# Decode key-page loading: odd latent groups moved from Pool gathers to SP page DMAs, rotary rows all gathered on Pool, ring of 18 slots

A Trainium2 kernel in raw Bass, reviewed for correctness before it was run.

## The reference

~~~python
import jax, jax.numpy as jnp
from jax import lax
import numpy as np
D_MODEL = 1024
BATCH = 1
SEQ = 1024
DEPTH = 1
DEC_BATCH = 8
DEC_SEQ = 8
PAST_LEN = 4096
PAGE_SIZE = 128
MLA_HEADS = 8
NOPE_DIM = 64
ROPE_DIM = 32
V_DIM = 64
Q_LORA = 384
KV_LORA = 256
MLA_WIDTH = MLA_HEADS * V_DIM
MLA_SCALE = (NOPE_DIM + ROPE_DIM) ** -0.5
ROPE_THETA = 10000.0
Q_BLOCK = 128
CONV_DIM = D_MODEL // 2
CONV_WIDTH = 3
MEM_LEN = 256
X_HEADS = 4
X_HEAD_DIM = 128
X_WIDTH = X_HEADS * X_HEAD_DIM
X_SCALE = X_HEAD_DIM ** -0.5
N_BRANCH = 3
NORM_EPS = 1e-6
DEEPNORM_ALPHA = (2 * DEPTH) ** 0.25
DEEPNORM_BETA = (8 * DEPTH) ** -0.25
NEG_INF = -1e30
SPLIT_SIZES = (Q_LORA, KV_LORA, ROPE_DIM, MLA_WIDTH,
               CONV_DIM, CONV_DIM, CONV_DIM, CONV_DIM,
               X_WIDTH, X_WIDTH, N_BRANCH * D_MODEL)
IN_COLS = int(sum(SPLIT_SIZES))
SPLIT_POINTS = tuple(int(v) for v in np.cumsum(SPLIT_SIZES)[:-1])
kernel_name = "hybrid_mla_shortconv_memxattn_step"
def _rms_norm(x, g):
    xf = x.astype(jnp.float32)
    y = xf * lax.rsqrt(jnp.mean(xf * xf, axis=-1, keepdims=True) + NORM_EPS)
    return (y * g.astype(jnp.float32)).astype(x.dtype)
def _layer_norm(x, g, b):
    xf = x.astype(jnp.float32)
    mu = jnp.mean(xf, axis=-1, keepdims=True)
    var = jnp.mean(jnp.square(xf - mu), axis=-1, keepdims=True)
    y = (xf - mu) * lax.rsqrt(var + NORM_EPS)
    return (y * g.astype(jnp.float32) + b.astype(jnp.float32)).astype(x.dtype)
def _rope(x, pos):
    half = ROPE_DIM // 2
    inv_freq = ROPE_THETA ** (-jnp.arange(half, dtype=jnp.float32) * (2.0 / ROPE_DIM))
    ang = pos.astype(jnp.float32)[:, None] * inv_freq[None, :]
    shape = (ang.shape[0],) + (1,) * (x.ndim - 3) + (half,)
    cos = jnp.cos(ang).reshape(shape)
    sin = jnp.sin(ang).reshape(shape)
    xf = x.astype(jnp.float32)
    x1, x2 = xf[..., :half], xf[..., half:]
    return jnp.concatenate([x1 * cos - x2 * sin, x1 * sin + x2 * cos], axis=-1).astype(x.dtype)
def _project(h, pos, w_in, q_norm_g, kv_norm_g, w_uq, w_uk):
    b, s, _ = h.shape
    (c_q, c_kv, k_r, z_mla, conv_b, conv_c, conv_h, z_conv,
     q_x, z_x, gates) = jnp.split(h @ w_in, SPLIT_POINTS, axis=-1)
    q = (_rms_norm(c_q, q_norm_g) @ w_uq).reshape(b, s, MLA_HEADS, NOPE_DIM + ROPE_DIM)
    q_lat = jnp.einsum("bshn,chn->bshc", q[..., :NOPE_DIM], w_uk)
    q_rope = _rope(q[..., NOPE_DIM:], pos)
    c_kv = _rms_norm(c_kv, kv_norm_g)
    k_r = _rope(k_r, pos)
    pre = conv_c * conv_h
    q_x = q_x.reshape(b, s, X_HEADS, X_HEAD_DIM)
    return q_lat, q_rope, c_kv, k_r, z_mla, conv_b, pre, z_conv, q_x, z_x, gates
def _latent_attention(q_lat, q_rope, ckv, kr, q_pos, k_pos):
    scores = (jnp.einsum("bqhc,btc->bhqt", q_lat, ckv)
              + jnp.einsum("bqhr,btr->bhqt", q_rope, kr)).astype(jnp.float32) * MLA_SCALE
    mask = k_pos[None, :] <= q_pos[:, None]
    scores = jnp.where(mask, scores, NEG_INF)
    p = jax.nn.softmax(scores, axis=-1).astype(ckv.dtype)
    return jnp.einsum("bhqt,btc->bqhc", p, ckv)
def _mla_prompt(q_lat, q_rope, c_kv, k_r, w_uv):
    b, s = q_lat.shape[:2]
    nb = s // Q_BLOCK
    pos = jnp.arange(s, dtype=jnp.int32)
    def to_blocks(t):
        return jnp.moveaxis(t.reshape((b, nb, Q_BLOCK) + t.shape[2:]), 1, 0)
    def one_block(args):
        ql, qr, qp = args
        return _latent_attention(ql, qr, c_kv, k_r, qp, pos)
    o = lax.map(one_block, (to_blocks(q_lat), to_blocks(q_rope), pos.reshape(nb, Q_BLOCK)))
    o = jnp.moveaxis(o, 0, 1).reshape(b, s, MLA_HEADS, KV_LORA)
    return jnp.einsum("bshc,chv->bshv", o, w_uv).reshape(b, s, MLA_WIDTH)
def _mla_sample(q_lat, q_rope, c_kv_new, k_r_new, cache_ckv, cache_kr, layer, page_table, w_uv):
    b, s = q_lat.shape[:2]
    past = page_table.shape[1] * PAGE_SIZE
    k_pos = jnp.arange(past + s, dtype=jnp.int32)
    q_pos = past + jnp.arange(s, dtype=jnp.int32)
    def one_seq(args):
        pt, ql, qr, cn, kn = args
        ckv = jnp.concatenate([cache_ckv[layer, pt].reshape(past, KV_LORA), cn], axis=0)
        kr = jnp.concatenate([cache_kr[layer, pt].reshape(past, ROPE_DIM), kn], axis=0)
        return _latent_attention(ql[None], qr[None], ckv[None], kr[None], q_pos, k_pos)[0]
    o = lax.map(one_seq, (page_table, q_lat, q_rope, c_kv_new, k_r_new))
    return jnp.einsum("bshc,chv->bshv", o, w_uv).reshape(b, s, MLA_WIDTH)
def _short_conv(pre, prev, conv_w):
    s = pre.shape[1]
    full = jnp.concatenate([prev, pre], axis=1)
    out = sum(conv_w[k] * full[:, k:k + s] for k in range(CONV_WIDTH))
    return out, full[:, -(CONV_WIDTH - 1):]
def _mem_kv(mem, w_mk, w_mv):
    b, m, _ = mem.shape
    return ((mem @ w_mk).reshape(b, m, X_HEADS, X_HEAD_DIM),
            (mem @ w_mv).reshape(b, m, X_HEADS, X_HEAD_DIM))
def _cross_attention(q_x, mem_k, mem_v):
    b, s = q_x.shape[:2]
    scores = jnp.einsum("bshd,bmhd->bhsm", q_x, mem_k).astype(jnp.float32) * X_SCALE
    p = jax.nn.softmax(scores, axis=-1).astype(mem_v.dtype)
    return jnp.einsum("bhsm,bmhd->bshd", p, mem_v).reshape(b, s, X_WIDTH)
def _merge(h, y_mla, z_mla, y_conv, z_conv, y_x, z_x, gates,
           w_p_mla, w_p_conv, w_p_x, w_o, ln_g, ln_b):
    b, s, d = h.shape
    g = jax.nn.sigmoid(gates.astype(jnp.float32)).astype(h.dtype).reshape(b, s, N_BRANCH, d)
    m = (g[:, :, 0] * ((y_mla * jax.nn.silu(z_mla)) @ w_p_mla)
         + g[:, :, 1] * ((y_conv * jax.nn.silu(z_conv)) @ w_p_conv)
         + g[:, :, 2] * ((y_x * jax.nn.silu(z_x)) @ w_p_x))
    return _layer_norm(DEEPNORM_ALPHA * h + m @ w_o, ln_g, ln_b)
def setup_inputs(seed: int = 0) -> dict:
    key = jax.random.key(seed)
    ks = iter(jax.random.split(key, 32))
    def nrm(shape, scale=1.0):
        return jax.random.normal(next(ks), shape, jnp.float32) * scale
    n_pages = PAST_LEN // PAGE_SIZE
    n_used = DEC_BATCH * n_pages
    n_pool = n_used + n_used // 4
    page_table = jax.random.permutation(next(ks), n_pool)[:n_used].reshape(DEC_BATCH, n_pages).astype(jnp.int32)
    L = DEPTH
    return {
        "x_prompt": nrm((BATCH, SEQ, D_MODEL)),
        "x_sample": nrm((DEC_BATCH, DEC_SEQ, D_MODEL)),
        "mem_prompt": nrm((BATCH, MEM_LEN, D_MODEL)),
        "cache_ckv": nrm((L, n_pool, PAGE_SIZE, KV_LORA)),
        "cache_kr": nrm((L, n_pool, PAGE_SIZE, ROPE_DIM)),
        "cache_conv": nrm((L, DEC_BATCH, CONV_WIDTH - 1, CONV_DIM)),
        "cache_mem_k": nrm((L, DEC_BATCH, MEM_LEN, X_HEADS, X_HEAD_DIM)),
        "cache_mem_v": nrm((L, DEC_BATCH, MEM_LEN, X_HEADS, X_HEAD_DIM)),
        "page_table": page_table,
        "w_in": nrm((L, D_MODEL, IN_COLS), D_MODEL ** -0.5),
        "q_norm_g": 1.0 + nrm((L, Q_LORA), 0.01),
        "kv_norm_g": 1.0 + nrm((L, KV_LORA), 0.01),
        "w_uq": nrm((L, Q_LORA, MLA_HEADS * (NOPE_DIM + ROPE_DIM)), Q_LORA ** -0.5),
        "w_uk": nrm((L, KV_LORA, MLA_HEADS, NOPE_DIM), KV_LORA ** -0.5),
        "w_uv": nrm((L, KV_LORA, MLA_HEADS, V_DIM), KV_LORA ** -0.5),
        "conv_w": nrm((L, CONV_WIDTH, CONV_DIM), CONV_WIDTH ** -0.5),
        "w_mk": nrm((L, D_MODEL, X_WIDTH), D_MODEL ** -0.5),
        "w_mv": nrm((L, D_MODEL, X_WIDTH), D_MODEL ** -0.5),
        "w_p_mla": nrm((L, MLA_WIDTH, D_MODEL), MLA_WIDTH ** -0.5),
        "w_p_conv": nrm((L, CONV_DIM, D_MODEL), CONV_DIM ** -0.5),
        "w_p_x": nrm((L, X_WIDTH, D_MODEL), X_WIDTH ** -0.5),
        "w_o": nrm((L, D_MODEL, D_MODEL), DEEPNORM_BETA * D_MODEL ** -0.5),
        "ln_g": 1.0 + nrm((L, D_MODEL), 0.01),
        "ln_b": nrm((L, D_MODEL), 0.01),
    }
def reference(x_prompt, x_sample, mem_prompt, cache_ckv, cache_kr, cache_conv, cache_mem_k,
              cache_mem_v, page_table, w_in, q_norm_g, kv_norm_g, w_uq, w_uk, w_uv, conv_w,
              w_mk, w_mv, w_p_mla, w_p_conv, w_p_x, w_o, ln_g, ln_b):
    pos_p = jnp.arange(x_prompt.shape[1], dtype=jnp.float32)
    pos_s = PAST_LEN + jnp.arange(x_sample.shape[1], dtype=jnp.float32)
    hp, hs = x_prompt, x_sample
    ckv_p, kr_p, conv_p, memk_p, memv_p, ckv_s, kr_s, conv_s = [], [], [], [], [], [], [], []
    for l in range(DEPTH):
        (q_lat, q_rope, c_kv, k_r, z_mla, conv_b, pre, z_conv,
         q_x, z_x, gates) = _project(hp, pos_p, w_in[l], q_norm_g[l], kv_norm_g[l], w_uq[l], w_uk[l])
        y_mla = _mla_prompt(q_lat, q_rope, c_kv, k_r, w_uv[l])
        zero_prev = jnp.zeros((hp.shape[0], CONV_WIDTH - 1, CONV_DIM), pre.dtype)
        conv_out, conv_state = _short_conv(pre, zero_prev, conv_w[l])
        mem_k, mem_v = _mem_kv(mem_prompt, w_mk[l], w_mv[l])
        y_x = _cross_attention(q_x, mem_k, mem_v)
        hp = _merge(hp, y_mla, z_mla, conv_b * conv_out, z_conv, y_x, z_x, gates,
                    w_p_mla[l], w_p_conv[l], w_p_x[l], w_o[l], ln_g[l], ln_b[l])
        ckv_p.append(c_kv); kr_p.append(k_r); conv_p.append(conv_state)
        memk_p.append(mem_k); memv_p.append(mem_v)
        (q_lat, q_rope, c_kv, k_r, z_mla, conv_b, pre, z_conv,
         q_x, z_x, gates) = _project(hs, pos_s, w_in[l], q_norm_g[l], kv_norm_g[l], w_uq[l], w_uk[l])
        y_mla = _mla_sample(q_lat, q_rope, c_kv, k_r, cache_ckv, cache_kr, l, page_table, w_uv[l])
        conv_out, conv_state = _short_conv(pre, cache_conv[l], conv_w[l])
        y_x = _cross_attention(q_x, cache_mem_k[l], cache_mem_v[l])
        hs = _merge(hs, y_mla, z_mla, conv_b * conv_out, z_conv, y_x, z_x, gates,
                    w_p_mla[l], w_p_conv[l], w_p_x[l], w_o[l], ln_g[l], ln_b[l])
        ckv_s.append(c_kv); kr_s.append(k_r); conv_s.append(conv_state)
    return (hp, hs,
            jnp.stack(ckv_p), jnp.stack(kr_p), jnp.stack(conv_p),
            jnp.stack(memk_p), jnp.stack(memv_p),
            jnp.stack(ckv_s), jnp.stack(kr_s), jnp.stack(conv_s))
_drawn_inputs = setup_inputs
def setup_inputs(seed=0):
    import zlib
    import numpy as np
    out = dict(_drawn_inputs(seed))
    spreads = {}
    factors = {'cache_ckv': 8.0,
     'cache_kr': 8.0,
     'cache_mem_k': 4.407,
     'cache_mem_v': 3.513,
     'q_norm_g': 8.0,
     'kv_norm_g': 5.642,
     'w_uq': 3.374,
     'w_uk': 3.754,
     'w_p_x': 3.294,
     'ln_g': 5.643,
     'ln_b': 5.817}
    for name, (base, spread) in spreads.items():
        noise = np.random.default_rng([zlib.crc32(name.encode()), seed]).standard_normal(out[name].shape)
        drawn = base * np.exp(spread * noise) if base else spread * noise
        out[name] = __import__('jax').numpy.asarray(drawn.astype(out[name].dtype))
    for name, factor in factors.items():
        out[name] = (out[name] * factor).astype(out[name].dtype)
    return out
~~~

## The kernel before

This version passed the check below.

Parts that the change does not touch are left out, as marked.

~~~python
from contextlib import ExitStack
import numpy as np
import concourse.bass as bass
from concourse import mybir
F32 = mybir.dt.float32
F32R = mybir.dt.float32r
I32 = mybir.dt.int32
ALU = mybir.AluOpType
ACT = mybir.ActivationFunctionType
AX = mybir.AxisListType.X
P = 128
BANK = 512
TOP = 229344
D = 1024
KT = D // P
SEQ, DECB, DECS, MEM = 1024, 8, 8, 256
CONV_W = 3
NS = DECB * DECS
T = SEQ + NS
NPT = SEQ // P
NT = NPT + 1
PAST, PAGE = 4096, 128
NPAGES = PAST // PAGE
H, NOPE, ROPE, VD = 8, 64, 32, 64
QK = NOPE + ROPE
HALF = ROPE // 2
QL, KVL = 384, 256
QT, CT = QL // P, KVL // P
MLAW, CONVD, XH, XD = H * VD, D // 2, 4, 128
XW = XH * XD
LAT = QL + KVL + ROPE
MLA_SCALE = float(QK) ** -0.5
X_SCALE = float(XD) ** -0.5
EPS = 1e-6
ALPHA = 2.0 ** 0.25
NEG = -1e30
C_ZM = LAT
C_B = C_ZM + MLAW
C_C = C_B + CONVD
C_H = C_C + CONVD
C_ZC = C_H + CONVD
C_QX = C_ZC + CONVD
C_ZX = C_QX + XW
C_G = C_ZX + XW
KV_EARLY, KV_MID, DEC_SPACE = 2, 3, 61088
PIECES = [(0, 384), (384, 352), (736, 352)]
NP = len(PIECES)
# ... lines 48 to 51 left out
class Map:
    def __init__(self, nc, at):
        self.nc, self.at = nc, at
    def __call__(self, name, shape, dt=F32):
        n = 4
        for s in shape[1:]:
            n *= s
        t = self.nc.alloc_sbuf_tensor_at(name, shape, dt, offset=self.at)
        self.at += (n + 31) // 32 * 32
        return t
def project_latents(nc, ps, a, k, at):
    m = Map(nc, k["low"])
    xs, junk = m("p1_xs", [P, 2, D]), m("p1_junk", [P, QL])
    W = LAT + XW
    m = Map(nc, k["high"])
    RAW, CUT = 7, 256
    wr = m("p1_wr", [P, RAW, LAT])
    NW = 2 * KT
# ... lines 70 to 330 left out
HEAD_PARTS = (2, 0, 3, 1)
def make_qkv(nc, ps, a, k, at):
# ... lines 333 to 345 left out
    LAST = NPT
# ... lines 347 to 536 left out
BLOCKS = [3, 0, 2, 1]
def prompt_attention(nc, ps, a, k, at):
# ... lines 539 to 543 left out
    PR, PT, LAG = 8, 4, 3
    QB = 2 * P
# ... lines 546 to 552 left out
    NB = len(blocks)
    units = [(h, 2 * j + e) for h, j in blocks for e in range(2)]
    NU = len(units)
# ... lines 556 to 559 left out
    PAIRS = [[((0, 0), (0, 1)), ((0, 2), (0, 3))], [((1, 0), (2, 0))], [((2, 1), (2, 2))], [((3, 0), (3, 1))]]
# ... lines 561 to 566 left out
    ring = []
    for g in range(NB + LAG):
        ring += chunks(g - LAG)[:2] + turns(g) + chunks(g - LAG)[2:]
    place = {r: p for p, r in enumerate(ring)}
    chunk_no = {r: c for c, r in enumerate([r for r in ring if r[0] == "chunk"])}
# ... lines 572 to 578 left out
    with ExitStack() as c:
# ... lines 580 to 606 left out
        def _(pe):
# ... lines 608 to 659 left out
            behind = []
            for g in range(NB + LAG):
                if g < NB:
                    scores(2 * g)
                if not pairs(g - LAG):
                    scores(2 * g + 1)
                    for item in turns(g):
                        turn(item)
                for x, pair in enumerate(pairs(g - LAG)):
                    for item in pair:
                        turn_probs(item)
# ... lines 671 to 681 left out
        def _(act):
# ... lines 683 to 704 left out
            def keep_low(g):
# ... lines 706 to 709 left out
                nc.scalar.activation(low[:, g % 2, q0:QB], ps[VD:2 * VD, 6 + g % 2, q0:QB], ACT.Copy).then_inc(low_done, 1)
            for g in range(NB + LAG + 1):
                mine = [item for item in chunks(g - LAG) if chunk_no[item] % 2 == 0]
                if 1 <= g <= NB:
                    exp(2 * g - 1)
# ... lines 715 to 720 left out
                for item in mine[1:]:
                    keep(item)
                if g > LAG:
                    keep_low(g - LAG - 1)
        @block.vector
        def _(dve):
# ... lines 727 to 749 left out
            def join(g):
                h, j = blocks[g]
                q0 = 0 if j else P
                out = k["y_mla"][(h % 2) * VD:(h % 2 + 1) * VD, h // 2, j * QB:(j + 1) * QB]
                dve.wait_ge(low_done, g + 1)
                if q0:
                    dve.tensor_copy(out[:, 0:q0], ps[0:VD, 6 + g % 2, 0:q0])
                dve.tensor_tensor(out[:, q0:QB], ps[0:VD, 6 + g % 2, q0:QB], low[:, g % 2, q0:QB],
                                  ALU.add).then_inc(y_done, 1)
            for g in range(NB + LAG + 1):
                mine = [item for item in chunks(g - LAG) if chunk_no[item] % 2 == 1]
                if 1 <= g <= NB:
                    recip(2 * g - 2)
                if g < NB:
                    row_max(2 * g)
                for item in mine[:1]:
                    keep(item)
                if 1 <= g <= NB:
                    recip(2 * g - 1)
                if g < NB:
                    row_max(2 * g + 1)
                for item in turns(g):
                    lower(item)
                for item in mine[1:]:
                    keep(item)
                if g > LAG:
                    join(g - LAG - 1)
        @block.gpsimd
        def _(pool):
            for n in range(NU):
                w = (units[n][1] + 1) * P
                pool.wait_ge(recd, n + 1)
                nc.gpsimd.tensor_scalar(pr[:, n % PR, 0:w], pr[:, n % PR, 0:w], rec[:, n % PR:n % PR + 1], None,
                                        ALU.mult).then_inc(normed, 1)
G = NPAGES // 4
NG = DECB * G
S, LAG, AHEAD, NAT, NSC, RAWR, IN_FLIGHT = 4, G, 6, G + 11, G + 4, 8, 4
def decode_space(nc, k, at):
    e = {}
    m = Map(nc, at)
    e["qlat"], e["qrope"] = m("p5_qlat", [P, CT, DECB, H * DECS]), m("p5_qrope", [P, DECB, H * DECS])
    e["mask"] = m("p5_mask", [H * DECS, DECB, NS])
    e["pages"], e["rows"] = m("p5_pages", [P, DECB * NPAGES], I32), m("p5_rows", [P, NG], I32)
    e["row_in"] = m("p5_row_in", [P, 1])
    e["raw_r"] = m("p5_rawr", [P, RAWR, 4 * ROPE])
    e["end"] = k["top"] + 4 * QT * H * QK - 16 * NAT * KVL
    assert m.at <= e["end"]
    m = Map(nc, e["end"])
    e["raw_c"] = m("p5_rawc", [P, NAT, 4, KVL])
    e["raw_in"] = [k["sem"](f"p5_raw_in{j}") for j in range(NAT)]
    e["raw_r_in"] = [k["sem"](f"p5_raw_r_in{j}") for j in range(RAWR)]
    e["q_rows"] = Map(nc, k["q_rows_at"])("p5_q_rows", [P, 2, KVL // 32, H * DECS])
    e["q_in"] = [k["sem"](f"p5_q_in{j}") for j in range(2)]
    e["keys_done"] = k["sem"]("p5_keys_done")
    m = Map(nc, k["keys_at"])
    e["kT"], e["rT"] = m("p5_kT", [P, 2 * S, 4, KVL // 32, 32]), m("p5_rT", [P, 2 * S, 4, 32])
    return e
def key_slot(n):
    return (n + S) % (2 * S)
def turn_key_group(dve, e, n):
    s = n % NAT
    dve.wait_ge(e["raw_in"][s], 16 * (n // NAT + 1))
    return dve.transpose(e["kT"][:, key_slot(n)].rearrange("p a d w -> p (a d w)"),
                         e["raw_c"][:, s].rearrange("p a c -> p (a c)"))
def turn_rotary(dve, e, n):
    for x in (n, n + 1):
        dve.wait_ge(e["raw_r_in"][x % RAWR], (64 if x % 2 else 16) * (x // RAWR + 1))
    s, x = n % RAWR, key_slot(n)
    return dve.transpose(e["rT"][:, x:x + 2].rearrange("p x a w -> p (x a w)"),
                         e["raw_r"][:, s:s + 2, :].rearrange("p x w -> p (x w)"))
def load_queries(sp, k, e, b):
    for i in range(4):
        sp.dma_start(e["q_rows"][32 * i:32 * (i + 1), b % 2, :, :], k["q_kept"][b]).then_inc(e["q_in"][b % 2], 16)
def gather_pages(nc, a, e, n):
    x = n - IN_FLIGHT
    if x >= 0:
        nc.gpsimd.wait_ge(e["raw_in"][x % NAT], 16 * (x // NAT + 1))
    rows_in = a["cache_ckv"].rearrange("o n (p a) c -> (o n p) (a c)", a=4)
    nc.gpsimd.indirect_dma_start(e["raw_c"][:, n % NAT, :, :].rearrange("p a c -> p (a c)"), None, rows_in,
                                 bass.IndirectOffsetOnAxis(e["rows"][:, n:n + 1], 0),
                                 bounds_check=32 * a["cache_ckv"].shape[1] - 1).then_inc(e["raw_in"][n % NAT], 16)
def load_rotary(sp, a, e, regs, n):
    s = n % RAWR
    sp.load(regs, e["pages"][0:1, 4 * n:4 * n + 4])
    for j in range(4):
        page = sp.snap(regs[j], min_val=0, max_val=a["cache_kr"].shape[1] - 1)
        sp.dma_start(e["raw_r"][32 * j:32 * (j + 1), s, :],
                     a["cache_kr"][0, bass.ds(page, 1)].rearrange("o (p a) c -> (o p) (a c)", a=4)
                     ).then_inc(e["raw_r_in"][s], 16)
def gather_rotary(nc, a, e, n):
    rows_in = a["cache_kr"].rearrange("o n (p a) c -> (o n p) (a c)", a=4)
    nc.gpsimd.indirect_dma_start(e["raw_r"][:, n % RAWR, :], None, rows_in,
                                 bass.IndirectOffsetOnAxis(e["rows"][:, n:n + 1], 0),
                                 bounds_check=32 * a["cache_ckv"].shape[1] - 1).then_inc(e["raw_r_in"][n % RAWR], 16)
def cross_prompt(nc, ps, a, k, at, e):
    m = Map(nc, at)
    MT = MEM // P
    mem, memTh = k["mem"], m("p4_memTh", [P, KT, MEM], F32R)
    wuk, qlat, qrope = k["ukv"][:, 0], e["qlat"], e["qrope"]
    w = k["w_mk"], m("p4_w", [P, KT, XW])
    mkv = m("p4_mkv", [P, 2, MT, XW])
    kT = m("p4_kT", [P, XH, MEM])
    PR = 4
    pr, pt = m("p4_pr", [P, PR, MEM]), m("p4_pt", [P, 2, MT, BANK])
    wukT, qsT = m("p5_wukT", [NOPE, H, KVL]), m("p5_qsT", [NOPE, H, NS])
    nmax, tot, rec = m("p4_nmax", [P, PR]), m("p4_tot", [P, PR]), m("p4_rec", [P, PR])
    assert m.at <= k["dec_at"]
    m = Map(nc, e["end"])
    memTl = m("p4_memTl", [P, KT, MEM], F32R)
    wh, wl = m("p4_wh", [P, 2, KT, XW], F32R), m("p4_wl", [P, 2, KT, XW], F32R)
    assert m.at <= TOP - 4 * 2 * CT * H * VD
    KV_BANK, LAT_BANK, KT_BANK = ((7, 4), (5, 6)), (1, 2), (0, 3)
    units = [(4 * b + i, h) for b in range(NPT // 4) for h in range(XH) for i in range(4)]
    NU = len(units)
    with ExitStack() as c:
        sem = lambda n: k["sem"]("p4_" + n)
        w_got, out = sem("w_got"), k["stored"][1]
        got, pages_in, rows_done = sem("got"), sem("pages_in"), sem("rows_done")
        q_turned, q_kept, uk_turned, uk_kept = sem("q_turned"), sem("q_kept"), sem("uk_turned"), sem("uk_kept")
        lat_done, lat_kept = sem("lat_done"), sem("lat_kept")
        turned, kv_done, kv_kept = sem("turned"), sem("kv_done"), sem("kv_kept")
        mh_done, ml_done, wh_done, wk_low, wv_low = (sem("mh_done"), sem("ml_done"), sem("wh_done"), sem("wk_low"),
                                                     sem("wv_low"))
        k_turned, kt_done = sem("k_turned"), sem("kt_done")
        scored, maxed, exped, recd = sem("scored"), sem("maxed"), sem("exped"), sem("recd")
        normed, p_turned, pt_done = sem("normed"), sem("p_turned"), sem("pt_done")
        o_done, y_kept, q_stored = sem("o_done"), sem("y_kept"), sem("q_stored")
        block = c.enter_context(nc.Block())
        @block.sync
        def _(sp):
            sp.dma_start(e["pages"][:, :], a["page_table"].rearrange("(o b) n -> o (b n)", o=1)
                         .broadcast_to((P, DECB * NPAGES))).then_inc(pages_in, 16)
            sp.dma_start(e["row_in"][:, :], a["row_in"]).then_inc(pages_in, 16)
            sp.dma_start(w[1][:, :, :], a["w_mv"][0].rearrange("(t p) n -> p t n", p=P)).then_inc(w_got, 16)
            sp.dma_start(e["mask"][:, :, :], a["new_mask"]).then_inc(got, 16)
            sp.wait_ge(pages_in, 32)
            regs = [sp.alloc_register(f"early_page{j}") for j in range(4)]
            sp.wait_ge(lat_kept, 1)
            for t in range(CT):
                for z in range(4):
                    sp.dma_start(k["q_kept"][:, :, 4 * t + z, :].rearrange("b r w -> r b w"),
                                 qlat[32 * z:32 * (z + 1), t, :, :]).then_inc(q_stored, 16)
            for n in range(1, RAWR, 2):
                load_rotary(sp, a, e, regs, n)
            sp.wait_ge(q_stored, 16 * 4 * CT)
            for b in range(2):
                load_queries(sp, k, e, b)
            sp.wait_ge(kv_kept, 4)
            sp.dma_start(a["new_mem_k"][0, 0].rearrange("(t p) h d -> p t (h d)", p=P), mkv[:, 0]).then_inc(out, 16)
            sp.dma_start(a["new_mem_v"][0, 0].rearrange("(t p) h d -> p t (h d)", p=P), mkv[:, 1]).then_inc(out, 16)
            sp.wait_ge(got, 16)
            sp.wait_ge(out, 32)
        @block.tensor
        def _(pe):
            for t in range(KT):
                for j in range(MT):
                    last = pe.transpose(ps[:, t // 2, (t % 2) * MEM + j * P:(t % 2) * MEM + (j + 1) * P],
                                        mem[:, j, t * P:(t + 1) * P], k["ident"][:, :])
                if t % 2:
                    last.then_inc(turned, 1)
            def memory(kind, low, chunks):
                for t in chunks:
                    if t % 2 == 0:
                        pe.wait_ge(ml_done, 4 if kind else t // 2 + 1)
                    pe.wait_ge(low, t + 1)
                    for n, (x, w) in enumerate(((memTh, wh), (memTh, wl), (memTl, wh))):
                        for j in range(MT):
                            last = pe.matmul(ps[:, KV_BANK[kind][j], :], x[:, t, j * P:(j + 1) * P], w[:, kind, t, :],
                                             start=(t == 0 and n == 0), stop=(t == KT - 1 and n == 2))
                            if t == KT - 1 and n == 2:
                                last.then_inc(kv_done, 1)
            memory(0, wk_low, range(4))
            pe.wait_ge(ml_done, 1)
            for h in range(H):
                last = pe.transpose(ps[0:QK, 0, h * NS:(h + 1) * NS], k["q_s"][:, h * QK:(h + 1) * QK],
                                    k["ident"][0:NS, 0:NS])
            last.then_inc(q_turned, 1)
            for t in range(CT):
                for j in range(H // 2):
                    last = pe.transpose(ps[:, 5 + t, j * P:(j + 1) * P], wuk[:, t, j * P:(j + 1) * P], k["ident"][:, :])
# ... lines 930 to 984 left out
        def _(act):
# ... lines 986 to 1000 left out
            for j in range(MT):
                act.wait_ge(kv_done, MT + j + 1)
                nc.scalar.activation(mkv[:, 1, j, :], ps[:, KV_BANK[1][j], :], ACT.Copy).then_inc(kv_kept, 1)
            def exp(n):
# ... lines 1005 to 1030 left out
        def _(dve):
# ... lines 1032 to 1057 left out
            for j in range(MT):
                dve.wait_ge(kv_done, j + 1)
                dve.tensor_copy(mkv[:, 0, j, :], ps[:, KV_BANK[0][j], :]).then_inc(kv_kept, 1)
            dve.wait_ge(pages_in, 32)
# ... lines 1062 to 1065 left out
            last.then_inc(rows_done, 1)
            dve.wait_ge(lat_done, 1)
            for t in range(CT):
                last = dve.tensor_copy(by_seq(qlat[:, t]),
                                       ps[:, LAT_BANK[t], :].rearrange("p (h b w) -> p h b w", b=DECB, w=DECS))
            last.then_inc(lat_kept, 1)
            dve.wait_ge(k_turned, 1)
            for j in range(2):
                last = dve.tensor_copy(kT[:, 2 * j:2 * j + 2, :].rearrange("p h w -> p (h w)"), ps[:, KT_BANK[j], :])
            last.then_inc(kt_done, 1)
            for n in range(NU + 1):
                if n < NU:
                    dve.wait_ge(scored, n + 1)
                    if n >= PR:
                        dve.wait_ge(exped, n - PR + 1)
                    dve.tensor_reduce(nmax[:, n % PR:n % PR + 1], ps[:, n % 3, 0:MEM], AX, ALU.max,
                                      negate=True).then_inc(maxed, 1)
                if n:
                    q = (n - 1) % PR
                    dve.wait_ge(exped, n)
                    if n > PR:
                        dve.wait_ge(normed, n - PR)
                    dve.reciprocal(rec[:, q:q + 1], tot[:, q:q + 1]).then_inc(recd, 1)
                    dve.wait_ge(recd, n)
                    dve.tensor_scalar(pr[:, q, :], pr[:, q, :], rec[:, q:q + 1], None, ALU.mult).then_inc(normed, 1)
                if n >= NU - 4 * S and n % 4 == 2:
                    x = (n - NU + 4 * S) // 4
                    turn_key_group(dve, e, x)
                    if x % 2:
                        turn_rotary(dve, e, x - 1).then_inc(e["keys_done"], 1)
        @block.gpsimd
        def _(pool):
            for t in range(KT):
                pool.wait_ge(wh_done, KT + t + 1)
                nc.gpsimd.tensor_tensor(wl[:, 1, t, :], w[1][:, t, :], f32(wh[:, 1, t, :]), ALU.subtract).then_inc(wv_low, 1)
            pool.wait_ge(rows_done, 1)
            for n in range(0, RAWR, 2):
                gather_rotary(nc, a, e, n)
            pool.wait_ge(kv_done, 4)
            for n in range(NAT):
                gather_pages(nc, a, e, n)
X_EARLY = [(0, t) for t in range(3, KT)] + [(1, t) for t in range(KT - 1)] + [(0, t) for t in range(3)]
X_LATE = [(1, KT - 1)]
def load_mem(sp, a, kv, b, done):
    for j, name in enumerate(("cache_mem_k", "cache_mem_v")):
        sp.dma_start(kv[:, j], a[name][0, b].rearrange("(t p) h d -> p t (h d)", p=P)).then_inc(done, 16)
def load_x(sp, k, late, part, t):
    sp.dma_start(f32((late["xh"], late["xl"])[part][:, t, :]), k["x_kept"][part][:, t, :]).then_inc(k["x_back"], 16)
def late_space(nc, k, e, at, dec_at):
    late = {}
    m = Map(nc, k["kv_at"])
    late["kv"] = m("p6_kv_early", [P, KV_EARLY, 2, MEM // P, XW])
    assert m.at <= k["dec_at"]
    m = Map(nc, at)
    late["q"] = m("p6_q", [P, DECB, XH, P // XH])
    assert m.at <= at + 4 * (2 * NT * ROPE + CT * NS + NS + KVL) == dec_at
    m = Map(nc, dec_at)
    late["kv_mid"] = m("p6_kv_mid", [P, KV_MID, 2, MEM // P, XW])
    late["kv_rest"] = m.at
    x_at = TOP - 8 * KT * T
    m = Map(nc, x_at)
    late["xh"], late["xl"] = m("p7_xh", [P, KT, T], F32R), m("p7_xl", [P, KT, T], F32R)
    def x_free(part, t):
        lo = x_at + 4 * T * (part * KT + t) - e["end"]
        slots = range(lo // (16 * KVL), min((lo + 4 * T - 1) // (16 * KVL), NAT - 1) + 1)
        return max(max(n for n in range(NG) if n % NAT == s) for s in slots) + 1
    late["x_free"] = x_free
    return late
def decode_attention(nc, ps, a, k, at, e, late):
    R = H * DECS
    HK = BANK // 2
    NB = KVL // 32
    raw_c, raw_r, raw_in, raw_r_in = e["raw_c"], e["raw_r"], e["raw_in"], e["raw_r_in"]
    qlat, qrope, mask, wuv = e["qlat"], e["qrope"], e["mask"], k["ukv"][:, 1]
    q_rows, q_in = e["q_rows"], e["q_in"]
    kT, rT = e["kT"], e["rT"]
    m = Map(nc, at + 8 * S * P * (NB + 1))
    sc, zero = m("p5_sc", [P, NSC, HK]), m("p5_zero", [P, HK])
    sn = m("p5_sn", [R, 2, NS])
    pt = m("p5_pt", [P, 2, 2, 2, P])
    ptn = m("p5_ptn", [NS, 2, R])
    gmax, nmax, mh = m("p5_gmax", [P, 2, G + 2]), m("p5_nmax", [P, 2]), m("p5_mh", [P, 2])
    tots, tot, rec = m("p5_tots", [P, 2, G + 1]), m("p5_tot", [P, 2]), m("p5_rec", [P, 2])
    tlow, tsum = m("p5_tlow", [R, 2]), m("p5_tsum", [R, 2])
    on, pair_id = m("p5_on", [P, KVL]), m("p5_pair_id", [P, R])
    oT = m("p5_oT", [P, CT, H, NS])
    SIDE = 4
    def probs_at(p):
        return 5 + p // 2 % 2, pt[:, p // 2 % 2]
    def acc(b):
        return 0 if b == DECB - 1 else 7
    assert m.at <= k["kv_at"]
    with ExitStack() as c:
        sem = lambda n: k["sem"]("p5_" + n)
        keys_done, scored, s_done = e["keys_done"], sem("scored"), sem("s_done")
        side_turned, side_kept, cleared = sem("side_turned"), sem("side_kept"), sem("cleared")
        upper, shifted, low_max, maxed, exped = (sem("upper"), sem("shifted"), sem("low_max"), sem("maxed"),
                                                 sem("exped"))
        tot_done, tot_shift, tot_sum, rec_low, recd = (sem("tot_done"), sem("tot_shift"), sem("tot_sum"),
                                                       sem("rec_low"), sem("recd"))
        p_turned, pt_done, pv_done = sem("p_turned"), sem("pt_done"), sem("pv_done")
        o_normed, o_turned, o_placed = sem("o_normed"), sem("o_turned"), sem("o_placed")
        y_done, q6_clear = sem("y_done"), sem("q6_clear")
        block = c.enter_context(nc.Block())
        item = lambda b, g: b * (G + 1) + g
        @block.sync
        def _(sp):
            regs = [sp.alloc_register(f"page{j}") for j in range(4)]
            for n in range(RAWR + 1, NG, 2):
                sp.wait_ge(keys_done, (n - RAWR) // 2 + 1)
                load_rotary(sp, a, e, regs, n)
                b = n // G
                if n % G == 3 and b >= 2:
                    sp.wait_ge(scored, (b - 1) * G // S)
                    load_queries(sp, k, e, b)
                b, late_by = divmod(n - (NG - G - 3), 6)
                if 0 <= b < KV_EARLY and not late_by:
                    load_mem(sp, a, late["kv"][:, b], b, k["kv_early"][b])
            mid = list(range(KV_EARLY, KV_EARLY + KV_MID))
            for part, t in X_EARLY:
                if mid and late["x_free"](part, t) > NG - LAG:
                    sp.wait_ge(scored, NG // S)
                    for b in mid:
                        load_mem(sp, a, late["kv_mid"][:, b - KV_EARLY], b, k["kv_early"][b])
                    mid = []
                sp.wait_ge(pv_done, late["x_free"](part, t))
                load_x(sp, k, late, part, t)
        @block.tensor
        def _(pe):
            def turn_side(j):
                if j:
                    pe.wait_ge(side_kept, j)
                pe.wait_ge(exped, j * (G + 1) + 1)
                last = pe.transpose(ps[0:NS, SIDE, 0:R], sn[:, j % 2, :], k["ident"][0:R, 0:R])
                if 0 < j < DECB - 1:
                    last = turn_out(j - 1)
                last.then_inc(side_turned, 1)
            def turn_out(b):
                pe.wait_ge(o_normed, b + 1)
                for t in range(CT):
                    last = pe.matmul(ps[:, SIDE, (1 + t) * R:(2 + t) * R], on[:, t * P:(t + 1) * P], pair_id[:, :],
                                     start=True, stop=True)
                return last
            def scores(n, part):
                b, new = n // G, n % G == G - S
                x = key_slot(n)
                cols = lambda i, f: ps[f * R:(f + 1) * R, i, 0:S * 64].rearrange("p (x w a) -> p x a w", x=S, a=2)
                if 0 in part:
                    pe.wait_ge(q_in[b % 2], 64 * (b // 2 + 1))
                    pe.wait_ge(s_done, item(b, n % G))
                    pe.wait_ge(keys_done, n // 2 + 2)
                for d in part:
                    for f in range(2):
# ... lines 1219 to 1236 left out
            def turn_probs(p):
# ... lines 1238 to 1240 left out
                for w in range(4):
                    last = pe.transpose(ps[:, probs_at(p)[0], w * P:(w + 1) * P], sc[:, (p + w // 2) % NSC, w % 2:HK:2],
                                        k["ident"][:, :])
                last.then_inc(p_turned, 1)
            def values(n):
# ... lines 1246 to 1253 left out
                for f in range(2):
                    for e in range(2):
                        last = pe.matmul(ps[e * R:(e + 1) * R, to, 0:KVL], held[:, n % 2, f, e * R:(e + 1) * R],
                                         raw_c[:, n % NAT, 2 * e + f, :], start=(g == 0 and f == 0 and e == 1),
                                         stop=(g == G - 1 and f == 1))
                last.then_inc(pv_done, 1)
            def pair(p):
                values(p)
                values(p + 1)
            pe.wait_ge(cleared, 1)
            for n in range(0, NG, S):
                p = n - LAG
                if p >= 0 and p % G == 0:
                    scores(n, range(NB // 2))
# ... lines 1268 to 1278 left out
            turn_side(DECB - 1)
            turn_probs(NG - G)
            for p in range(NG - G, NG, 2):
                if p + 2 < NG:
                    turn_probs(p + 2)
                pair(p)
                if p == NG - G:
                    pe.wait_ge(side_kept, DECB)
                    turn_out(DECB - 2).then_inc(o_turned, 1)
# ... lines 1288 to 1299 left out
        def _(act):
# ... lines 1301 to 1307 left out
            def probs(p):
                bank, held = probs_at(p)
                act.wait_ge(p_turned, p // 2 + 1)
                if p >= 4:
                    act.wait_ge(pv_done, p - 2)
                nc.scalar.activation(held.rearrange("p g f w -> p (g f w)"), ps[:, bank, :],
                                     ACT.Copy).then_inc(pt_done, 1)
            def exps(b, g):
# ... lines 1316 to 1318 left out
                r = R if g < 0 else P
                x = sn[:, b % 2, :] if g < 0 else sc[:, (b * G + g) % NSC, :]
                nc.scalar.activation(x, x, ACT.Exp, bias=nmax[0:r, b % 2:b % 2 + 1],
                                     accum_out=tots[0:r, b % 2, g + 1:g + 2]).then_inc(exped, 1)
            def finish(b):
                act.wait_ge(pv_done, (b + 1) * G)
                act.wait_ge(recd, b + 1)
                nc.scalar.activation(on[:, :], ps[:, acc(b), 0:KVL], ACT.Copy,
# ... lines 1327 to 1345 left out
        def _(dve):
            def keys(n):
# ... lines 1348 to 1350 left out
                turn_key_group(dve, e, n + 1)
                turn_rotary(dve, e, n).then_inc(keys_done, 1)
            def keep_scores(n):
                b, g = n // G, n % G
                it = item(b, g)
                dve.wait_ge(scored, n // S + 1)
                if n >= NSC:
                    dve.wait_ge(p_turned, (n - NSC) // 2 + 1)
                if g == 0 and b >= 2:
                    dve.wait_ge(maxed, b - 1)
                by_row = lambda x: x.rearrange("p (i w) -> p i w", i=4)
                src = ps[:, 0:4, n % S * 64:(n % S + 1) * 64]
                dve.tensor_tensor_reduce(by_row(sc[:, n % NSC, :]), src, by_row(zero[:, :]), 1.0, -3e38, ALU.add, ALU.max,
                                         gmax[:, b % 2, g:g + 1]).then_inc(s_done, 1)
                if g == G - 1:
# ... lines 1366 to 1386 left out
            def probs(p):
                bank, held = probs_at(p)
                dve.wait_ge(p_turned, p // 2 + 1)
                dve.wait_ge(pv_done, p - 2)
                dve.tensor_copy(held.rearrange("p g f w -> p (g f w)"), ps[:, bank, :]).then_inc(pt_done, 1)
            def total(b):
# ... lines 1393 to 1410 left out
            def finish(b):
                dve.wait_ge(pv_done, (b + 1) * G)
                dve.wait_ge(recd, b + 1)
                dve.tensor_scalar(on[:, :], ps[:, acc(b), 0:KVL], rec[:, b % 2:b % 2 + 1], None, ALU.mult).then_inc(o_normed, 1)
# ... lines 1415 to 1423 left out
            dve.wait_ge(cleared, 1)
            keys(S)
            for n in range(0, NG, S):
                p = n - LAG
                if p >= 0 and p % G == S:
                    total(p // G)
                for x in range(n, n + S):
                    keep_scores(x)
                for x in (n + AHEAD, n + AHEAD + 2):
                    if x < NG:
                        keys(x)
            side(DECB - 1)
            for p in range(NG - G, NG, 2):
                probs(p)
                if p == NG - G:
                    finish(DECB - 2)
                if p == NG - G + 2:
                    place_out(DECB - 2)
                if p == NG - G + 4:
                    total(DECB - 1)
            finish(DECB - 1)
            place_out(DECB - 1)
            dve.wait_ge(pv_done, NG)
            q6 = late["q"]
            dve.memset(q6[:, :, :, :], 0.0).then_inc(q6_clear, 1)
            dve.wait_ge(q6_clear, 1)
            for h in range(XH):
                dve.tensor_copy(q6[:, :, h, 0:DECS], k["qx_s"][:, h, :].rearrange("p (b s) -> p b s", s=DECS))
            dve.wait_ge(y_done, 1)
            src = ps[0:VD, 2, :].rearrange("p (j z w) -> p j z w", z=2, w=NS)
            for z in range(2):
                dve.tensor_copy(k["y_mla"][z * VD:(z + 1) * VD, :, SEQ:T], src[:, :, z, :])
        @block.gpsimd
        def _(pool):
            for n in range(-2 * S, NG, S):
                for x in range(n + NAT - LAG, n + NAT - LAG + S):
                    if NAT <= x < NG:
                        pool.wait_ge(pv_done, x - NAT + 1)
                        gather_pages(nc, a, e, x)
                for x in range(n + AHEAD + RAWR, n + AHEAD + RAWR + S, 2):
                    if RAWR <= x < NG:
                        pool.wait_ge(keys_done, (x - RAWR) // 2 + 1)
                        gather_rotary(nc, a, e, x)
def merge_jobs():
    jobs = []
    for br, z0 in ((1, C_ZC), (2, C_ZX), (0, C_ZM)):
        for j in range(4):
            if br == 1:
                jobs += [("c", br, j, C_C + j * P), ("h", br, j, C_H + j * P), ("b", br, j, C_B + j * P)]
            jobs.append(("z", br, j, z0 + j * P))
        gates = [("gate", br, d, C_G + br * D + d * P) for d in range(KT)]
        projs = [("proj", br, d, d * P) for d in range(KT)]
        jobs += gates + projs if br == 0 else [job for pair in zip(gates, projs) for job in pair]
    return jobs
UK, RAW, HL, ST, EARLY = 4, 4, 6, 8, 4
def merge_units(jobs):
    return [(j, u) for j, job in enumerate(jobs) for u in range(1 if job[0] == "proj" else 2)]
def merge_space(nc, k, at, late):
    e = {}
    m = Map(nc, at)
    e["mt_at"] = m.at
    e["mt"] = m("p7_mt", [P, KT, T])
    e["u_at"] = m.at
    e["uh"], e["ul"] = m("p7_uh", [P, 4, T], F32R), m("p7_ul", [P, 4, T], F32R)
    e["stage"] = m("p7_stage", [P, ST, PIECES[0][1]])
    e["st"] = m("p7_st", [P, 4, 2 + 2 * DECB])
    e["wr"] = m("p7_wr", [P, RAW, UK, P])
    e["pt_at"] = m.at + 4 * EARLY * UK * P
    e["wh"], e["wl"] = m("p7_wh", [P, HL, UK, P], F32R), m("p7_wl", [P, HL, UK, P], F32R)
    e["cc"], e["ccT"] = m("p7_cc", [2 * DECB, CONVD]), m("p7_ccT", [P, 4, 2 * DECB])
    e["cw"] = m("p7_cw", [P, CONV_W, 4])
    e["x_at"] = TOP - 8 * KT * T
    assert m.at <= e["x_at"]
    e["xh"], e["xl"] = late["xh"], late["xl"]
    e["kv_early"], e["kv_mid"], e["kv_rest"], e["q"] = late["kv"], late["kv_mid"], late["kv_rest"], late["q"]
    e["spare_at"] = m.at
# ... lines 1500 to 1508 left out
def cross_decode(nc, ps, a, k, at, e):
    m = Map(nc, e["kv_rest"])
    FIRST = KV_EARLY + KV_MID
# ... lines 1512 to 1515 left out
    MT = MEM // P
    R = P // XH
# ... lines 1518 to 1679 left out
def merge(nc, ps, a, k, e):
# ... lines 1681 to 1708 left out
    NU, NPC = len(units), len(pieces)
    TAIL = next(g for g, (n, _) in enumerate(pieces) if jobs[n][:2] == ("proj", 0))
    WO = 2 * KT
# ... lines 1712 to 2031 left out
def hybrid_step(nc, a):
    with ExitStack() as c:
        ps = c.enter_context(nc.psum_tensor("ps", [P, 8, BANK], F32))
        keep = Map(nc, (nc.sbuf_base + 63) // 32 * 32)
        sems = []
        def sem(name):
            sems.append(nc.alloc_semaphore(name=name))
# ... lines 2039 to 2043 left out
        stored = [c.enter_context(nc.semaphore(f"stored{j}")) for j in range(5)]
        kv_early = [c.enter_context(nc.semaphore(f"kv_early{b}")) for b in range(KV_EARLY + KV_MID)]
        x_back = c.enter_context(nc.semaphore("x_back"))
        k = {"ident": keep("ident", [P, P]), "sem": sem, "stored": stored, "kv_early": kv_early, "x_back": x_back}
        k["x_kept"] = [nc.dram_tensor(f"x_kept{j}", [P, KT, T], F32).ap() for j in range(2)]
        k["q_kept"] = nc.dram_tensor("q_kept", [DECB, 32, KVL // 32, H * DECS], F32).ap()
# ... lines 2050 to 2086 left out
def tables():
    pos = np.zeros((NT, P), np.float32)
    pos[:NPT] = np.arange(SEQ, dtype=np.float32).reshape(NPT, P)
    pos[NPT, :NS] = np.tile(PAST + np.arange(DECS, dtype=np.float32), DECB)
# ... lines 2091 to 2105 left out
_INS = ["x_prompt", "x_sample", "mem_prompt", "cache_ckv", "cache_kr", "cache_conv", "cache_mem_k", "cache_mem_v",
        "page_table", "w_in", "q_norm_g", "kv_norm_g", "w_uq", "w_uk", "w_uv", "conv_w", "w_mk", "w_mv", "w_p_mla",
        "w_p_conv", "w_p_x", "w_o", "ln_g", "ln_b"]
_OUTS = [("y_p", (1, SEQ, D)), ("y_s", (DECB, DECS, D)), ("new_ckv_p", (1, 1, SEQ, KVL)),
# ... lines 2110 to 2112 left out
def kernel(**inputs):
# ... lines 2114 to 2119 left out
    for name, x in arrays.items():
        a[name] = nc.dram_tensor(name, x.shape, mybir.dt.from_np(x.dtype), kind="ExternalInput").ap()
    for name, shape in _OUTS:
        a[name] = nc.dram_tensor(name, shape, F32, kind="ExternalOutput").ap()
# ... lines 2124 to 2127 left out
~~~

## The change

The change splits the large latent-cache loads of the paged decode between two issuing queues. Even groups still come by indirect gather on Pool. Odd groups come by four register-addressed page DMAs on SP, and the small rotary rows are now all gathered on Pool. The ring `raw_c` shrinks from 19 to 18 slots so that a slot keeps the parity of its group, which lets each slot's semaphore count 16 or 64 per load.

~~~diff
--- before.py
+++ after.py
@@ -782,9 +782,9 @@
                 nc.gpsimd.tensor_scalar(pr[:, n % PR, 0:w], pr[:, n % PR, 0:w], rec[:, n % PR:n % PR + 1], None,
                                         ALU.mult).then_inc(normed, 1)
 G = NPAGES // 4
 NG = DECB * G
-S, LAG, AHEAD, NAT, NSC, RAWR, IN_FLIGHT = 4, G, 6, G + 11, G + 4, 8, 4
+S, LAG, AHEAD, NAT, NSC, RAWR, IN_FLIGHT = 4, G, 6, G + 10, G + 4, 8, 4
 def decode_space(nc, k, at):
     e = {}
     m = Map(nc, at)
     e["qlat"], e["qrope"] = m("p5_qlat", [P, CT, DECB, H * DECS]), m("p5_qrope", [P, DECB, H * DECS])
@@ -807,36 +807,36 @@
 def key_slot(n):
     return (n + S) % (2 * S)
 def turn_key_group(dve, e, n):
     s = n % NAT
-    dve.wait_ge(e["raw_in"][s], 16 * (n // NAT + 1))
+    dve.wait_ge(e["raw_in"][s], (64 if n % 2 else 16) * (n // NAT + 1))
     return dve.transpose(e["kT"][:, key_slot(n)].rearrange("p a d w -> p (a d w)"),
                          e["raw_c"][:, s].rearrange("p a c -> p (a c)"))
 def turn_rotary(dve, e, n):
     for x in (n, n + 1):
-        dve.wait_ge(e["raw_r_in"][x % RAWR], (64 if x % 2 else 16) * (x // RAWR + 1))
+        dve.wait_ge(e["raw_r_in"][x % RAWR], 16 * (x // RAWR + 1))
     s, x = n % RAWR, key_slot(n)
     return dve.transpose(e["rT"][:, x:x + 2].rearrange("p x a w -> p (x a w)"),
                          e["raw_r"][:, s:s + 2, :].rearrange("p x w -> p (x w)"))
 def load_queries(sp, k, e, b):
     for i in range(4):
         sp.dma_start(e["q_rows"][32 * i:32 * (i + 1), b % 2, :, :], k["q_kept"][b]).then_inc(e["q_in"][b % 2], 16)
 def gather_pages(nc, a, e, n):
-    x = n - IN_FLIGHT
+    x = n - 2 * IN_FLIGHT
     if x >= 0:
         nc.gpsimd.wait_ge(e["raw_in"][x % NAT], 16 * (x // NAT + 1))
     rows_in = a["cache_ckv"].rearrange("o n (p a) c -> (o n p) (a c)", a=4)
     nc.gpsimd.indirect_dma_start(e["raw_c"][:, n % NAT, :, :].rearrange("p a c -> p (a c)"), None, rows_in,
                                  bass.IndirectOffsetOnAxis(e["rows"][:, n:n + 1], 0),
                                  bounds_check=32 * a["cache_ckv"].shape[1] - 1).then_inc(e["raw_in"][n % NAT], 16)
-def load_rotary(sp, a, e, regs, n):
-    s = n % RAWR
+def load_pages(sp, a, e, regs, n):
+    s = n % NAT
     sp.load(regs, e["pages"][0:1, 4 * n:4 * n + 4])
     for j in range(4):
-        page = sp.snap(regs[j], min_val=0, max_val=a["cache_kr"].shape[1] - 1)
-        sp.dma_start(e["raw_r"][32 * j:32 * (j + 1), s, :],
-                     a["cache_kr"][0, bass.ds(page, 1)].rearrange("o (p a) c -> (o p) (a c)", a=4)
-                     ).then_inc(e["raw_r_in"][s], 16)
+        page = sp.snap(regs[j], min_val=0, max_val=a["cache_ckv"].shape[1] - 1)
+        sp.dma_start(e["raw_c"][32 * j:32 * (j + 1), s, :, :].rearrange("p a c -> p (a c)"),
+                     a["cache_ckv"][0, bass.ds(page, 1)].rearrange("o (p a) c -> (o p) (a c)", a=4)
+                     ).then_inc(e["raw_in"][s], 16)
 def gather_rotary(nc, a, e, n):
     rows_in = a["cache_kr"].rearrange("o n (p a) c -> (o n p) (a c)", a=4)
     nc.gpsimd.indirect_dma_start(e["raw_r"][:, n % RAWR, :], None, rows_in,
                                  bass.IndirectOffsetOnAxis(e["rows"][:, n:n + 1], 0),
@@ -888,10 +888,11 @@
             for t in range(CT):
                 for z in range(4):
                     sp.dma_start(k["q_kept"][:, :, 4 * t + z, :].rearrange("b r w -> r b w"),
                                  qlat[32 * z:32 * (z + 1), t, :, :]).then_inc(q_stored, 16)
-            for n in range(1, RAWR, 2):
-                load_rotary(sp, a, e, regs, n)
+            sp.wait_ge(kv_done, 4)
+            for n in range(1, NAT, 2):
+                load_pages(sp, a, e, regs, n)
             sp.wait_ge(q_stored, 16 * 4 * CT)
             for b in range(2):
                 load_queries(sp, k, e, b)
             sp.wait_ge(kv_kept, 4)
@@ -1098,12 +1099,12 @@
             for t in range(KT):
                 pool.wait_ge(wh_done, KT + t + 1)
                 nc.gpsimd.tensor_tensor(wl[:, 1, t, :], w[1][:, t, :], f32(wh[:, 1, t, :]), ALU.subtract).then_inc(wv_low, 1)
             pool.wait_ge(rows_done, 1)
-            for n in range(0, RAWR, 2):
+            for n in range(RAWR):
                 gather_rotary(nc, a, e, n)
             pool.wait_ge(kv_done, 4)
-            for n in range(NAT):
+            for n in range(0, NAT, 2):
                 gather_pages(nc, a, e, n)
 X_EARLY = [(0, t) for t in range(3, KT)] + [(1, t) for t in range(KT - 1)] + [(0, t) for t in range(3)]
 X_LATE = [(1, KT - 1)]
 def load_mem(sp, a, kv, b, done):
@@ -1170,11 +1171,11 @@
         item = lambda b, g: b * (G + 1) + g
         @block.sync
         def _(sp):
             regs = [sp.alloc_register(f"page{j}") for j in range(4)]
-            for n in range(RAWR + 1, NG, 2):
-                sp.wait_ge(keys_done, (n - RAWR) // 2 + 1)
-                load_rotary(sp, a, e, regs, n)
+            for n in range(NAT + 1 - NAT % 2, NG, 2):
+                sp.wait_ge(pv_done, n - NAT + 1)
+                load_pages(sp, a, e, regs, n)
                 b = n // G
                 if n % G == 3 and b >= 2:
                     sp.wait_ge(scored, (b - 1) * G // S)
                     load_queries(sp, k, e, b)
@@ -1456,12 +1457,12 @@
         @block.gpsimd
         def _(pool):
             for n in range(-2 * S, NG, S):
                 for x in range(n + NAT - LAG, n + NAT - LAG + S):
-                    if NAT <= x < NG:
+                    if NAT <= x < NG and x % 2 == 0:
                         pool.wait_ge(pv_done, x - NAT + 1)
                         gather_pages(nc, a, e, x)
-                for x in range(n + AHEAD + RAWR, n + AHEAD + RAWR + S, 2):
+                for x in range(n + AHEAD + RAWR, n + AHEAD + RAWR + S):
                     if RAWR <= x < NG:
                         pool.wait_ge(keys_done, (x - RAWR) // 2 + 1)
                         gather_rotary(nc, a, e, x)
 def merge_jobs():
~~~

## The check

The check is the build for the chip, then a run in the instruction-level simulator with its race detector on. The run must end, and the outputs must be finite and agree with the reference within bounds. The ways it can end:

A. it passes
B. a data race: two accesses to the same memory (SBUF, PSUM or DRAM) that nothing orders, a PSUM bank conflict among them
C. a semaphore race: a wait that different increments can meet, or an increment or clear that is not ordered with a wait and can change what the wait sees
D. deadlock or hang: instructions wait on each other for ever, whether the build finds the cycle, the simulator stops, or the run times out
E. NaN or inf turns up in an output or on the way
F. wrong values: finite, but they differ from the reference by more than the check allows
G. a read of memory that was never written or still holds another tile's data, or an access out of bounds
H. the build refuses the kernel: no space, an operand or instruction that the hardware rules do not allow, or a check of the builder such as low-precision accumulation
I. the chip stops the program with an error

## The review, before the run

Constants: G=8, NG=64, NAT=18, RAWR=8, LAG=8, AHEAD=6.

**Semaphore counts.** NAT is even, so slot `n % 18` has the parity of n. An even slot gets 16 per gather. An odd slot gets four DMAs of 16. `turn_key_group` waits `(64 if n % 2 else 16) * (n // NAT + 1)`, the full sum each time. All eight `raw_r_in` semaphores now get 16 per load, and `turn_rotary` waits for that. A slot's next increments come only after `pv_done` or `keys_done`, hence after the DVE wait. `gather_pages` looks back `2 * IN_FLIGHT` = 8 groups, so x stays even and 16 is the right unit.

**Coverage.** Early loads are even 0..16 and odd 1..17. Later, SP runs 19..63 step 2. Pool takes even 18..62 and rotary 8..63. No group is missed or loaded twice. SP still visits n = 19, 27, …, 59 for `load_queries`, and n = 53 and 59 for `load_mem`.

**Reuse of `raw_c`.** SP waits `pv_done >= n - NAT + 1`, so `values(n-18)` has finished. PE had already waited `keys_done` for that group, which orders the DVE transpose too. In `cross_prompt`, SP waits `kv_done` 4 before writing over `memTl`, `wh` and `wl`. Pool's gathers use the same condition.

**Reuse of `raw_r`.** `gather_rotary(x)` waits `(x - RAWR) // 2 + 1` on `keys_done`, which covers the pair of group x-8. This also holds for odd x.

**Deadlock.** In iteration n, DVE turns groups up to n+9.
- Odd n+9 needs `values(n-9)`, and even n+8 needs `values(n-10)`. Both are in the pair n-10 of PE iteration n-4. The old ring needed `values(n-10)` from the same pair.
- Rotary up to n+9 comes from Pool loop n-8, whose page waits reach only `pv_done` n-13.
- Queries for b follow the load of 8b+3, which needs `pv_done` 8b-14. PE has passed 8b-8 before `scores(8b)`.
- In `cross_prompt`, the new `kv_done` wait on SP blocks nothing that `kv_done` depends on.

**Addressing.** `load_pages` puts page 4n+j in partitions 32j..32j+31 as `[32, 1024]`, in the same `(p a)` order as the gather's `(o n p) (a c)`. The form is the old rotary load with 256 columns, and the bound comes from `cache_ckv`. Four DMAs fill all 128 partitions.

**Layout, the place of least trust.** `e["end"]` rises by 4096. `memTl`+`wh`+`wl` take 8192+32768+32768 = 73728 bytes, exactly 18 slots, so they now end at `k["top"]` + 9216. The assert allows 221152. This holds if `k["top"]` is at most 211936, which is TOP less `ukv` (8192) and the 9216-byte `w_uq` area. The hidden code must confirm it. The expression for `e["end"]` and the clamp in `x_free` point that way. The extra 4096 bytes seem to lie over `w_uq`, dead after `make_qkv`.

**`x_free` with 18 slots.** The end of the ring is fixed, so slot numbers fall by one along with NAT-1, and no range becomes empty. `X_EARLY` now starts with waits of 62, 63, 64, 64 and then 48. That is a poor order, but each wait covers the last user of its slots.

**`kv_mid` load.** It now comes before all x loads, after `scored` 16 and SP's own `pv_done` 46. Formerly `pv_done` 56 came first. The region appears to overlie the turned keys, `kT`. `scores(60)` has waited `keys_done` 32, so every turn and gather is finished.

**Pool queue.** Up to eight rotary gathers can be outstanding instead of four, and page gathers stay at four.

**Numerics.** The same bytes feed the same arithmetic.

Chances: A 84%, B 4%, C 2%, D 4%, E 0.5%, F 1%, G 1%, H 3%, I 0.5%.

Forecast: A.

## The result

The version passed the check. It also gave the right result on a Trainium2 chip.

## An earlier try

An earlier version of this change failed with a data race:

~~~text
RaceCondition: Single-core race (core 0)
WRITE(p5_rawc_4569) without proper synchronization with prior op READ(p4_memTl_4584) which is PE instruction #2169, but this WRITE is only synchronized with PE instructions through #2156. The current op is SDMA packets on HWDGE queue of SP (qSPDynamicHW) engines 0,1,2,3,4,5,6,7,8,9,10,11,12,13,14,15 (#68 on engine 0).
Prior Instruction I-5052 :  PE Matmult out=[dt.float32@ps_set+2560:[[4096, 128], [1, 512]]] in=[dt.float32r@p4_wh_4585_set+7168:[[8192, 128], [1, 512]], dt.float32r@p4_memTl_4584_set+1536:[[2048, 128], [1, 128]]] start_tensor_calc=False stop_tensor_calc=False tile_size=(128, 128) tile_position=(0, 0) 
Current Instruction I-4611 :  SP DMACopy out=[dt.float32@p5_rawc_4569_set+1024:[[18432, 32], [1, 1024]], R64[SP_bcreg0_lo:SP_bcreg0_hi]] in=[dt.float32@cache_ckv_set:R[SP_tmp_4609][[1024, 32], [1, 1024]], R64[SP_bcreg0_lo:SP_bcreg0_hi]] queue=qSPDynamicHW mode=Copy oob_is_err=True cce_op=AluOpType.bypass single_packet=False ant_dge_precooked=True  update:S[p5_raw_in1]+=16
~~~

From that version to this one:

~~~diff
--- before.py
+++ after.py
@@ -883,18 +883,19 @@
             sp.dma_start(w[1][:, :, :], a["w_mv"][0].rearrange("(t p) n -> p t n", p=P)).then_inc(w_got, 16)
             sp.dma_start(e["mask"][:, :, :], a["new_mask"]).then_inc(got, 16)
             sp.wait_ge(pages_in, 32)
             regs = [sp.alloc_register(f"early_page{j}") for j in range(4)]
             sp.wait_ge(lat_kept, 1)
             for t in range(CT):
                 for z in range(4):
                     sp.dma_start(k["q_kept"][:, :, 4 * t + z, :].rearrange("b r w -> r b w"),
                                  qlat[32 * z:32 * (z + 1), t, :, :]).then_inc(q_stored, 16)
+            sp.wait_ge(kv_done, 4)
             for n in range(1, NAT, 2):
                 load_pages(sp, a, e, regs, n)
             sp.wait_ge(q_stored, 16 * 4 * CT)
             for b in range(2):
                 load_queries(sp, k, e, b)
             sp.wait_ge(kv_kept, 4)
             sp.dma_start(a["new_mem_k"][0, 0].rearrange("(t p) h d -> p t (h d)", p=P), mkv[:, 0]).then_inc(out, 16)
             sp.dma_start(a["new_mem_v"][0, 0].rearrange("(t p) h d -> p t (h d)", p=P), mkv[:, 1]).then_inc(out, 16)
             sp.wait_ge(got, 16)
~~~

## Which parts matter

Each of these was run through the same check:

- the change without its part at lines 811 to 816 (from `dve.wait_ge(e["raw_in"][s], 16 * (n // NAT + 1))`) of the kernel before: failed with a semaphore race ("SemaphoreRace: DVE (I-5703) waits for semaphore $112 p5_raw_in1 >= 16, which can be met by SP (I-4612) (incremented it to 16) and also by SP (I-4633) (incremented it to 64): on hardware the wait may pass after either.")

## Why

With G = 8, `NAT` is 18, `NG` is 64 and `RAWR` is 8.

**First use of the ring over `cross_prompt`'s buffers.** `raw_c` and `memTl` both start at `e["end"]`. A ring slot is 4096 bytes per partition. `memTl`, `wh` and `wl` take 8192, 32768 and 32768 bytes, which is exactly 18 slots. So every early page load writes over an operand of `memory(...)`.

The order comes from `sp.wait_ge(kv_done, 4)` ahead of `load_pages`. `kv_done` is raised once per `j` and kind, at `t == KT - 1 and n == 2`, so 4 means both kinds have finished. Pool has the matching `pool.wait_ge(kv_done, 4)` before its page gathers.

The earlier try lacked SP's wait and raced. Its write at element 1024 with row step 18432 is slot 1, updating `p5_raw_in1`. The read at `memTl` element 1536 is t = 6, since each t takes 256, and `wh` element 7168 is kind 1, t = 6. So the page could land under the value projection. The wait already present, `sp.wait_ge(lat_kept, 1)`, was too early: the report has the write synchronised with PE only through #2156, and the read is #2169. The printed difference between the two versions is that one line, so it decides.

**Counts on `raw_in`.** An even group adds 16 by one gather. An odd group adds 64 by four DMAs on one semaphore. Because `NAT` is even, a slot keeps the parity of its groups, and `(64 if n % 2 else 16) * (n // NAT + 1)` is always the full sum. With lines 811 to 816 left as before, the check reported a semaphore race: `p5_raw_in1 >= 16` could be met at 16 and also at 64. That run also kept the old rotary wait, 64 for odd groups against 16 now posted. It stopped at the race, so what the rotary half alone does is not run.

Keeping `NAT` at 19 would mix the units: slot 1 would take 64 for group 1 and then 16 for group 20, whose wait of 32 group 1 already meets. This is not run.

**Reuse of a slot.** SP waits `sp.wait_ge(pv_done, n - NAT + 1)`, so `values(n - 18)` has finished reading. The rotary path's `keys_done` wait, left there, would count key turns and not the values matmul. This is not run.

**Coverage.** SP loads 1..17 early and 19..63 later, 32 odd groups. Pool loads 0..16 early and 18..62 later, 32 even groups. `NAT + 1 - NAT % 2` gives 19. SP's loop still meets `n % G == 3` for the queries and 53 and 59 for `load_mem`.

**Rotary.** All 64 groups come by `gather_rotary`. The first eight fill the ring in `cross_prompt`; each later one is behind `(x - RAWR) // 2 + 1` on `keys_done`, which covers the turned pair that holds x − 8. `turn_rotary` waits 16 per load, which is what one gather posts.

**Progress.** DVE turns up to group n + 9 in iteration n. That odd group now needs `values(n - 9)`, where the 19-slot ring needed `values(n - 10)`. Since n is a multiple of 4, n − 10 is even and both fall in one PE `pair`. The passing run shows there is no cycle.

**Not settled.** `k["top"]` stands in lines left out, so what the end of the ring overlies cannot be checked by reading; the pass shows no unordered access there. Which of the other edits are needed one by one is not shown.

## On a chip

The chip run gave the right result, so nothing about correctness on that run stays open; whether every timing would behave the same, and whether the split is faster, nothing shown says. By the Trainium skill's "DMA: Bandwidth & Descriptors", a DMA's engines finish independently and only the full semaphore count means that all data landed, which is why the 64 for four page DMAs matters on silicon as well.

## The review in hindsight

The review forecast A and was right. Two of its steps are the ones the runs confirm: "In `cross_prompt`, SP waits `kv_done` 4 before writing over `memTl`, `wh` and `wl`", which is the line the earlier try lacked, and its semaphore count, "the full sum each time", which the run without lines 811 to 816 confirms. It also computed that the three operands fill exactly 18 slots, which is why every early load writes over an operand of `memory(...)`.

One step rests on hidden code: the waits "62, 63, 64, 64 and then 48" are stated as fact, but they depend on `k["top"]`; they come out so at 211936. The review had named that value as the upper limit its layout allows, with the hidden code still to confirm it. The argument that each wait covers the last user of its slots does not need the exact numbers.

## What to carry to other kernels

When a load moves to another issuing queue, list what the old queue had already waited for and check that the new queue waits for each of those that its loads still need; here SP needed the `kv_done` wait that Pool had. Compare the byte ranges of buffers placed by hand at one address, because the names do not show that they overlap. When the number of DMAs per load changes, recompute every wait on that semaphore as the full sum, and check that each ring slot always gets the same kind of load.
